# A change to a kernel

A Trainium2 kernel in Tile. Each change is traced through the code before it is run; then its result is given, and at the end why.

## The inputs

From the reference program:

~~~python
D_MODEL = 1024
BATCH = 1
SEQ = 512
DEPTH = 2
CTX_LEN = 256
GRID_W = 64
N_EVEN = (DEPTH + 1) // 2
N_ODD = DEPTH // 2
EPS = 1e-6
MLA_HEADS = 8
QK_NOPE = 64
QK_ROPE = 32
QK_HEAD = QK_NOPE + QK_ROPE
V_HEAD = 64
Q_LORA = 384
KV_LORA = 256
ROPE_BASE = 10000.0
Q_BLOCK = 128
FNET_GROUPS = 4
FNET_GROUP_W = 128
FNET_W = FNET_GROUPS * FNET_GROUP_W
CONF_GROUPS = 4
CONF_W = 512
CONF_WIDTH = 31
SC_W = 512
SC_WIDTH = 3
D_FF = -(-8 * D_MODEL // (3 * 256)) * 256
EVEN_KV_END = Q_LORA + KV_LORA + QK_ROPE
EVEN_IN = EVEN_KV_END + FNET_W
EVEN_MIX = MLA_HEADS * V_HEAD + FNET_W
ODD_IN = 2 * CONF_W + 3 * SC_W
ODD_MIX = CONF_W + SC_W
kernel_name = 'hybrid_mla_fnet_conformer_shortconv_dit'
_drawn_inputs = setup_inputs
def setup_inputs(seed: int = 0) -> dict:
    key = jax.random.key(seed)
    keys = iter(jax.random.split(key, 40))
    def normal(shape, scale):
        return jax.random.normal(next(keys), shape, jnp.float32) * scale
    def gain(shape):
        return 1.0 + 0.05 * jax.random.normal(next(keys), shape, jnp.float32)
    E, O, L, D = N_EVEN, N_ODD, DEPTH, D_MODEL
    return {
        'x': normal((BATCH, SEQ, D), 1.0),
        'c': normal((BATCH, D), 1.0),
        'ctx': normal((BATCH, CTX_LEN, D), 1.0),
        'c_ctx': normal((D,), 1.0),
        'ada_w': normal((L, D, 6 * D), 0.5 * D ** -0.5),
        'ada_b': normal((L, 6 * D), 0.02),
        'norm1_g': gain((L, D)),
        'norm2_g': gain((L, D)),
        'ffn_w1': normal((L, D, D_FF), D ** -0.5),
        'ffn_w3': normal((L, D, D_FF), D ** -0.5),
        'ffn_w2': normal((L, D_FF, D), D_FF ** -0.5),
        'a_w_in': normal((E, D, EVEN_IN), D ** -0.5),
        'a_q_ln_g': gain((E, Q_LORA)),
        'a_kv_ln_g': gain((E, KV_LORA)),
        'a_w_uq': normal((E, Q_LORA, MLA_HEADS, QK_HEAD), Q_LORA ** -0.5),
        'a_w_uk': normal((E, KV_LORA, MLA_HEADS, QK_NOPE), KV_LORA ** -0.5),
        'a_w_uv': normal((E, KV_LORA, MLA_HEADS, V_HEAD), KV_LORA ** -0.5),
        'a_q_norm_g': gain((E, QK_HEAD)),
        'a_k_norm_g': gain((E, QK_HEAD)),
        'a_w_out': normal((E, EVEN_MIX, D), EVEN_MIX ** -0.5),
        'b_w_in': normal((O, D, ODD_IN), D ** -0.5),
        'b_conf_dw': normal((O, CONF_WIDTH, CONF_W), CONF_WIDTH ** -0.5),
        'b_conf_dw_b': normal((O, CONF_W), 0.02),
        'b_conf_ln_g': gain((O, CONF_W)),
        'b_conf_ln_b': normal((O, CONF_W), 0.02),
        'b_sc_dw': normal((O, SC_WIDTH, SC_W), SC_WIDTH ** -0.5),
        'b_w_out': normal((O, ODD_MIX, D), ODD_MIX ** -0.5),
    }
def setup_inputs(seed=0):
    import zlib
    import numpy as np
    out = dict(_drawn_inputs(seed))
    spreads = {}
    factors = {'ctx': 7.054,
     'c_ctx': 2.785,
     'a_q_ln_g': 8.0,
     'a_kv_ln_g': 8.0,
     'a_w_uq': 3.09,
     'a_w_uk': 3.393,
     'a_q_norm_g': 8.0,
     'a_k_norm_g': 8.0,
     'b_conf_dw_b': 8.0,
     'b_conf_ln_g': 49.45,
     'b_conf_ln_b': 122.67,
     'norm2_g': 5.574}
    for name, (base, spread) in spreads.items():
        noise = np.random.default_rng([zlib.crc32(name.encode()), seed]).standard_normal(out[name].shape)
        drawn = base * np.exp(spread * noise) if base else spread * noise
        out[name] = jnp.asarray(drawn.astype(out[name].dtype))
    for name, factor in factors.items():
        out[name] = (out[name] * factor).astype(out[name].dtype)
    return out
~~~

## The kernel

This version passes the check below.

~~~python
from contextlib import ExitStack
import numpy as np
import concourse.bass as bass
import concourse.tile as tile
from concourse import mybir
from concourse._compat import with_exitstack
F32 = mybir.dt.float32
F32R = mybir.dt.float32r
BF16 = mybir.dt.bfloat16
AF = mybir.ActivationFunctionType
ALU = mybir.AluOpType
AX = mybir.AxisListType
PSUM = bass.MemoryType.PSUM
P = 128
D = 1024
KT = 8
S = 512
HS = 256
CT = 256
NK = CT + S
NH = 8
DH = 96
FF = 22
EPS = 1e-6
SA1, PU, PEC, PEG, PES, RB, TB, AB = 12, 6, 0, 0, 0, 3, 4, 2
W2CHUNKS = ((0, 8), (8, 8), (16, 6))
_VEC = {}
_off = 0
for _n, _w in (
    ("ada_b", 96), ("norm1", 16), ("norm2", 16), ("qln", 3), ("kvln", 2), ("qg", 1), ("kg", 1),
    ("dw", 124), ("dwb", 4), ("lng", 4), ("lnb", 4), ("scdw", 12),
):
    _VEC[_n] = (_off, _w)
    _off += _w
NVEC = _off
@with_exitstack
def tile_dit(
    ctx: ExitStack, tc: tile.TileContext,
    xT, ctxT, cc, ccT, ada, adan, vecs, rows, rope, ident_in, dft128, dftc, dfts,
    w_in0, w_cq, w_uq, w_uk, w_uv, w_out0, w_in1, w_out1, w1, w3, w2, out,
):
    nc = tc.nc
    V, A, G, T = nc.vector, nc.scalar, nc.gpsimd, nc.tensor
    const = ctx.enter_context(tc.tile_pool(name="const", bufs=1))
    units = ctx.enter_context(tc.tile_pool(name="units", bufs=3))
    big = ctx.enter_context(tc.tile_pool(name="big", bufs=1))
    tmp = ctx.enter_context(tc.tile_pool(name="tmp", bufs=4))
    sm = ctx.enter_context(tc.tile_pool(name="sm", bufs=2))
    pp = ctx.enter_context(tc.tile_pool(name="pp", bufs=8, space=PSUM))
    uid = [0]
    def nm(base):
        uid[0] += 1
        return f"{base}_{uid[0]}"
    def ps(shape=(P, S)):
        return pp.tile([P, S], F32, tag="ps", name=nm("ps"))
    def t2k(n=S):
        return tmp.tile([P, n], F32, tag="t", bufs=TB, name=nm("t"))
    def slot(i, shape, dt=F32):
        return big.tile(shape, dt, tag=f"S{i}", name=nm(f"s{i}"))
    def f32(ap):
        return ap.bitcast(F32)
    def split(hi, lo, src, eng=None):
        A.copy(hi, src)
        (eng or V).tensor_sub(lo, src, f32(hi))
    def unit(src, n, lo_eng=None, parts=P):
        raw = units.tile([P, 1032], F32, tag="wraw", bufs=RB, name=nm("wraw"))
        hi = units.tile([P, 1032], F32R, tag="whi", name=nm("whi"))
        lo = units.tile([P, 1032], F32R, tag="wlo", name=nm("wlo"))
        nc.sync.dma_start(raw[:, :n], src)
        split(hi[:, :n], lo[:, :n], raw[:, :n], lo_eng)
        return hi, lo
    def mm3(o, wh, wl, ah, al, start, stop):
        T.matmul(o, wh, ah, start=start, stop=False)
        T.matmul(o, wh, al, start=False, stop=False)
        T.matmul(o, wl, ah, start=False, stop=stop)
    X = [const.tile([P, S], F32, name=f"x{k}") for k in range(KT)]
    for k in range(KT):
        nc.sync.dma_start(X[k], xT[k])
    scb = const.tile([P, D], F32, name="scb")
    nc.sync.dma_start(scb, cc[0:1, :].partition_broadcast(P))
    vec = const.tile([P, NVEC], F32, name="vec")
    nc.sync.dma_start(vec, vecs)
    ident = const.tile([P, P], F32, name="ident")
    nc.sync.dma_start(ident, ident_in)
    ones = const.tile([P, P], F32, name="ones")
    V.memset(ones, 1.0)
    nhalf = const.tile([P, 1], F32, name="nhalf")
    V.memset(nhalf, -0.5)
    A.activation(scb, scb, AF.Silu)
    sc2 = const.tile([P, KT, 2], F32, name="sc2")
    nc.sync.dma_start(sc2, ccT)
    A.activation(sc2, sc2, AF.Silu)
    def vc(name, i=0, n=1):
        o = _VEC[name][0]
        return vec[:, o + i:o + i + n]
    def rsqrt_small(dst, src, n):
        G.tensor_tensor(dst, src, nhalf.to_broadcast([P, n]), ALU.pow)
    def ada_tile(dst, src, scv, raw=None, pin=False):
        if raw is None:
            raw = units.tile([P, D], F32, tag="ada", bufs=AB, name=nm("ada"))
            nc.sync.dma_start(raw, src)
        i = V.tensor_tensor_reduce(raw, raw, scv, 1.0, 0.0, ALU.mult, ALU.add, accum_out=dst)
        if pin:
            tc.keep_in_program_order(i)
    mods = {}
    def ada_gp(l, key):
        if key in ("s1", "s2"):
            gp = const.tile([P, KT], F32, name=f"gp_{l}_{key}")
            mods[l, key, "gp"] = gp
            V.scalar_tensor_tensor(gp, mods[l, key][:, 1::2], 1.0, vc("norm1" if key == "s1" else "norm2", l * 8, 8),
                                   ALU.add, ALU.mult)
    def ada_pe(m, base, n, which, then):
        st = {}
        def job(j):
            raw = units.tile([P, D], F32, tag="ada", bufs=AB, name=nm("adan"))
            nc.sync.dma_start(raw, adan[base + j])
            if j % 4 == 0:
                st["p"] = ps()
            o = st["p"][:, 2 * (j % 4):2 * (j % 4) + 2]
            for k in range(KT):
                T.matmul(o, raw[:, k * P:(k + 1) * P], sc2[:, k, :], start=(k == 0), stop=(k == KT - 1))
            if j % 4 == 3:
                V.tensor_add(m[:, j - 3:j + 1], st["p"][:, which:8:2], vc("ada_b", base + j - 3, 4))
            if j == n - 1:
                then()
        return [(lambda j=j: job(j)) for j in range(n)]
    def ada_jobs(l, key, base, n, pin=True, pe=False):
        m = const.tile([P, n], F32, name=f"m_{l}_{key}")
        mods[l, key] = m
        if pe:
            return ada_pe(m, base, n, 0, lambda: ada_gp(l, key))
        jobs = []
        for j in range(n):
            def job(j=j):
                ada_tile(m[:, j:j + 1], ada[l * 48 + base + j], scb, pin=pin)
                if j == n - 1:
                    V.tensor_add(m, m, vc("ada_b", l * 48 + base, n))
                    ada_gp(l, key)
            jobs.append(job)
        return jobs
    bg = []
    def pump(n):
        for _ in range(min(n, len(bg))):
            bg.pop(0)()
    def rstd_1(stat_mms, n, count):
        nt = n // P
        st = ps()
        for t in range(nt):
            stat_mms(st[:, 2 * t:2 * t + 2], t)
        ms = sm.tile([P, 4], F32, tag="ms", name=nm("ms"))
        V.tensor_scalar(ms[:, :nt], st[:, 0:2 * nt:2], 1.0 / count, EPS, ALU.mult, ALU.add)
        r = sm.tile([P, 4], F32, tag="r", name=nm("r"))
        rsqrt_small(r[:, :nt], ms[:, :nt], nt)
        dg = t2k()
        V.tensor_tensor(
            dg[:, :n].rearrange("p (t c) -> p t c", c=P), ident.unsqueeze(1).to_broadcast([P, nt, P]),
            r[:, :nt].unsqueeze(2).to_broadcast([P, nt, P]), ALU.mult)
        return dg
    def rstd_2(dg, n):
        b = ps()
        T.matmul(b[:, :n], ones, dg[:, :n], start=True, stop=True)
        return b
    def acc_stats(acc):
        return lambda o, t: T.matmul(o, acc[:, t * P:(t + 1) * P], ones[:, 0:2], start=True, stop=True)
    def rb_copy(b, n):
        rb = tmp.tile([P, HS], F32, tag="rb", bufs=2, name=nm("rb"))
        A.copy(rb[:, :n], b[:, :n])
        return rb
    def norm_tile(xk, rb, gp, sh, hi, lo):
        n = xk.shape[-1]
        t = t2k()
        V.scalar_tensor_tensor(t[:, :n], xk, gp, rb, ALU.mult, ALU.mult)
        A.activation(hi, t[:, :n], AF.Identity, bias=sh)
        V.scalar_tensor_tensor(lo, t[:, :n], sh, f32(hi), ALU.add, ALU.subtract)
    def alloc_h():
        hh = [slot(0, [P, 4, S], F32R), slot(1, [P, 4, S], F32R)]
        hl = [slot(2, [P, 4, S], F32R), slot(3, [P, 4, S], F32R)]
        return (lambda k, a=0, b=S: hh[k // 4][:, k % 4, a:b]), (lambda k, a=0, b=S: hl[k // 4][:, k % 4, a:b])
    accs = {}
    HALF = ((0, HS), (HS, S))
    class Norm:
        def __init__(self, sq, gp, shcols):
            self.sq, self.gp, self.shcols, self.dg, self.h = sq, gp, shcols, {}, None
        def s1(self, i):
            a, b = HALF[i]
            self.dg[i] = rstd_1(acc_stats(accs[self.sq][:, a:b]), HS, D)
        def s2(self, i):
            if self.h is None:
                self.h = alloc_h()
            hh, hl = self.h
            a, b = HALF[i]
            rb = rb_copy(rstd_2(self.dg[i], HS), HS)
            for k in range(KT):
                norm_tile(X[k][:, a:b], rb, self.gp[:, k:k + 1], self.shcols(k), hh(k, a, b), hl(k, a, b))
    delayed = []
    def later(n, fn):
        delayed.append([n, fn])
    def tick():
        for d in list(delayed):
            d[0] -= 1
            if d[0] <= 0:
                delayed.remove(d)
                d[1]()
    def flush():
        while delayed:
            tick()
    def residual(m, psum, gcol, a, b, sq):
        V.scalar_tensor_tensor(X[m][:, a:b], psum, gcol, X[m][:, a:b], ALU.mult, ALU.add)
        if sq is None:
            return
        if m == 0:
            accs[sq] = tmp.tile([P, S], F32, tag="acc", bufs=1, name=nm("acc"))
            A.activation(accs[sq][:, a:b], X[m][:, a:b], AF.Square)
        else:
            s = t2k()
            A.activation(s[:, a:b], X[m][:, a:b], AF.Square)
            V.tensor_add(accs[sq][:, a:b], accs[sq][:, a:b], s[:, a:b])
    acc0 = tmp.tile([P, S], F32, tag="acc", bufs=1, name="acc0")
    for k in range(KT):
        if k == 0:
            A.activation(acc0, X[0], AF.Square)
        else:
            q = t2k()
            A.activation(q, X[k], AF.Square)
            V.tensor_add(acc0, acc0, q)
    m0 = const.tile([P, 16], F32, name="m0")
    gp0 = const.tile([P, KT], F32, name="gp0")
    h_hi, h_lo = alloc_h()
    wkv = [slot(4 + i, [P, 3, 2, 288], F32R) for i in range(3)]
    wfn = [slot(7 + i, [P, 2, 2, S], F32R) for i in range(4)]
    def wkvt(k, hl, a, b):
        return wkv[k // 3][:, k % 3, hl, a:b]
    kv_ps, kr_ps, fn_ps = [], None, []
    for k in range(KT):
        apair = slot((11, 12, 13)[k % 3], [P, 2, D])
        for s in range(2):
            nc.sync.dma_start(apair[:, s, :], ada[2 * k + s])
            ada_tile(m0[:, 2 * k + s:2 * k + s + 1], None, scb, apair[:, s, :])
        raw = units.tile([P, 1032], F32, tag="wraw", bufs=RB, name=nm("wraw"))
        nc.sync.dma_start(raw[:, :800], w_in0[k])
        split(wkvt(k, 0, 0, 288), wkvt(k, 1, 0, 288), raw[:, :288])
        split(wfn[k // 2][:, k % 2, 0, :], wfn[k // 2][:, k % 2, 1, :], raw[:, 288:800])
        V.tensor_add(m0[:, 2 * k:2 * k + 2], m0[:, 2 * k:2 * k + 2], vc("ada_b", 2 * k, 2))
        V.scalar_tensor_tensor(gp0[:, k:k + 1], m0[:, 2 * k + 1:2 * k + 2], 1.0, vc("norm1", k), ALU.add, ALU.mult)
        if k == 0:
            b = rstd_2(rstd_1(acc_stats(acc0), S, D), S)
            rb0 = tmp.tile([P, S], F32, tag="acc", bufs=1, name="rb0")
            A.copy(rb0, b)
            kv_ps = [ps(), ps()]
            kr_ps = ps()
            fn_ps = [ps() for _ in range(4)]
        norm_tile(X[k], rb0, gp0[:, k:k + 1], m0[:, 2 * k:2 * k + 1], h_hi(k), h_lo(k))
        st, sp = k == 0, k == KT - 1
        for i in range(2):
            mm3(kv_ps[i], wkvt(k, 0, i * P, (i + 1) * P), wkvt(k, 1, i * P, (i + 1) * P), h_hi(k), h_lo(k), st, sp)
        mm3(kr_ps[:32], wkvt(k, 0, 256, 288), wkvt(k, 1, 256, 288), h_hi(k), h_lo(k), st, sp)
        for i in range(4):
            c = slice(i * P, (i + 1) * P)
            mm3(fn_ps[i], wfn[k // 2][:, k % 2, 0, c], wfn[k // 2][:, k % 2, 1, c], h_hi(k), h_lo(k), st, sp)
    kr = const.tile([P, 6, 32], F32, name="kr")
    def kr_tok(p, t0, nt):
        kT = t2k()
        V.tensor_copy(kT[:32, :nt * P], p[:32, :nt * P])
        o = ps()
        for t in range(nt):
            T.transpose(o[:, t * 32:(t + 1) * 32], kT[:32, t * P:(t + 1) * P], ident[:32, :32])
        V.tensor_copy(kr[:, t0:t0 + nt, :].rearrange("p t c -> p (t c)"), o[:, :nt * 32])
    ckv_h = slot(9, [P, 2, NK], F32R)
    ckv_l = slot(10, [P, 2, NK], F32R)
    xf_h = slot(7, [P, 4, S], F32R)
    xf_l = slot(8, [P, 4, S], F32R)
    r_kv = sm.tile([P, 6], F32, tag="r_kv", bufs=1, name="r_kv")
    r_q = sm.tile([P, 4], F32, tag="r_q", bufs=1, name="r_q")
    def evac_lat(psums, n, hi, lo, c0, gname, r_dst, count):
        sqt = []
        for i, p in enumerate(psums):
            q = t2k()
            A.activation(q[:, :n], p[:, :n], AF.Square)
            sqt.append(q)
            g = vc(gname, i)
            A.activation(hi[:, i, c0:c0 + n], p[:, :n], AF.Identity, scale=g)
            V.scalar_tensor_tensor(lo[:, i, c0:c0 + n], p[:, :n], g, f32(hi[:, i, c0:c0 + n]), ALU.mult, ALU.subtract)
        def stats():
            nt = n // P
            st = ps()
            for t in range(nt):
                for i in range(len(psums)):
                    T.matmul(st[:, 2 * t:2 * t + 2], sqt[i][:, t * P:(t + 1) * P], ones[:, 0:2],
                             start=(i == 0), stop=(i == len(psums) - 1))
            ms = sm.tile([P, 4], F32, tag="ms", name=nm("ms"))
            V.tensor_scalar(ms[:, :nt], st[:, 0:2 * nt:2], 1.0 / count, EPS, ALU.mult, ALU.add)
            rsqrt_small(r_dst, ms[:, :nt], nt)
        return stats
    kv_stats = evac_lat(kv_ps, S, ckv_h, ckv_l, CT, "kvln", r_kv[:, 2:6], 256)
    for i in range(4):
        split(xf_h[:, i, :], xf_l[:, i, :], fn_ps[i])
    rp = const.tile([P, 4, 32], F32, name="rp")
    nc.sync.dma_start(rp, rope)
    gq = const.tile([P, 192], F32, name="gq")
    nc.sync.dma_start(gq, rows.partition_broadcast(P))
    tabs = {}
    for nme, o in (("q", 0), ("k", 96)):
        g1t = const.tile([P, 4, 32], F32, name=f"tab1{nme}")
        g2t = const.tile([P, 4, 32], F32, name=f"tab2{nme}")
        def gb(a):
            return gq[:, o + a:o + a + 16].unsqueeze(1).to_broadcast([P, 4, 16])
        V.tensor_mul(g1t[:, :, 0:16], rp[:, :, 0:16], gb(64))
        V.tensor_mul(g1t[:, :, 16:32], rp[:, :, 0:16], gb(80))
        V.tensor_mul(g2t[:, :, 0:16], rp[:, :, 16:32], gb(80))
        V.tensor_mul(g2t[:, :, 16:32], rp[:, :, 16:32], gb(64))
        tabs[nme] = (g1t, g2t)
    def weave(main, *fillers):
        n = len(main)
        done = [0] * len(fillers)
        for i, m in enumerate(main):
            m()
            for j, f in enumerate(fillers):
                upto = -(-(i + 1) * len(f) // n)
                while done[j] < upto:
                    f[done[j]]()
                    done[j] += 1
    if not PEC:
        sccb = slot(14, [P, D])
        nc.sync.dma_start(sccb, cc[1:2, :].partition_broadcast(P))
        A.activation(sccb, sccb, AF.Silu)
    cx = slot(13, [P, KT, CT])
    nc.sync.dma_start(cx, ctxT)
    cm = const.tile([P, 16], F32, name="cm")
    cgp = const.tile([P, KT], F32, name="cgp")
    cst = {}
    def ctx_ada(k, s):
        def f():
            ada_tile(cm[:, 2 * k + s:2 * k + s + 1], ada[2 * k + s], sccb, pin=True)
            if (k, s) == (KT - 1, 1):
                V.tensor_add(cm, cm, vc("ada_b", 0, 16))
                V.scalar_tensor_tensor(cgp, cm[:, 1::2], 1.0, vc("norm1", 0, 8), ALU.add, ALU.mult)
        return f
    def ctx_sq(k):
        def f():
            if k == 0:
                cst["acc"] = tmp.tile([P, S], F32, tag="acc", bufs=1, name="cacc")
                A.activation(cst["acc"][:, :CT], cx[:, 0, :], AF.Square)
            else:
                q = t2k()
                A.activation(q[:, :CT], cx[:, k, :], AF.Square)
                V.tensor_add(cst["acc"][:, :CT], cst["acc"][:, :CT], q[:, :CT])
        return f
    def ctx_s1():
        cst["dg"] = rstd_1(acc_stats(cst["acc"][:, :CT]), CT, D)
    def ctx_s2():
        cst["rb"] = rb_copy(rstd_2(cst["dg"], CT), CT)
    hc_h = slot(11, [P, KT, CT], F32R)
    hc_l = slot(12, [P, KT, CT], F32R)
    def ctx_h(k):
        def f():
            norm_tile(cx[:, k, :], cst["rb"], cgp[:, k:k + 1], cm[:, 2 * k:2 * k + 1], hc_h[:, k, :], hc_l[:, k, :])
        return f
    cq_h = slot(14, [P, 3, S], F32R)
    cq_l = slot(13, [P, 3, S], F32R)
    cq_ps = []
    def cq_unit(i):
        def f():
            wh, wl = unit(w_cq[i], D)
            p = ps()
            for k in range(KT):
                c = slice(k * P, (k + 1) * P)
                mm3(p, wh[:, c], wl[:, c], h_hi(k), h_lo(k), k == 0, k == KT - 1)
            cq_ps.append(p)
        return f
    def cgp_make():
        V.scalar_tensor_tensor(cgp, cm[:, 1::2], 1.0, vc("norm1", 0, 8), ALU.add, ALU.mult)
    if PEC:
        ada_c = ada_pe(cm, 0, 16, 1, cgp_make)
    else:
        ada_c = [ctx_ada(k, s) for k in range(KT) for s in range(2)]
    csq = [ctx_sq(k) for k in range(KT)]
    g1s = ada_jobs(0, "g1", 16, 8, pe=PEG)
    weave([cq_unit(0), lambda: (kv_stats(), kr_tok(kr_ps, 2, 4)), cq_unit(1), cq_unit(2)], g1s)
    def out_half(w_src, half, hi, lo, gcol, sq, nxt=None):
        ust = {}
        def step(m, a, b):
            def f():
                if m // 2 not in ust:
                    ust[m // 2] = unit(w_src[half, m // 2], D)
                wh, wl = ust[m // 2]
                if ("p", m) not in ust:
                    ust["p", m] = ps()
                p = ust["p", m][:, a:b]
                for k in range(4):
                    c = slice(((m % 2) * 4 + k) * P, ((m % 2) * 4 + k + 1) * P)
                    mm3(p, wh[:, c], wl[:, c], hi(k, a, b), lo(k, a, b), k == 0, k == 3)
                residual(m, p, gcol[:, m:m + 1], a, b, sq)
            return f
        if nxt is None:
            return [step(m, 0, S) for m in range(8)]
        steps = [step(m, 0, S) for m in range(4)] + [step(m, 0, HS) for m in range(4, 8)]
        return steps + [step(4, HS, S), lambda: nxt.s1(0), step(5, HS, S), step(6, HS, S), lambda: nxt.s2(0),
                        step(7, HS, S)]
    yf_h = slot(2, [P, 4, S], F32R)
    yf_l = slot(3, [P, 4, S], F32R)
    fst = {}
    def f_load():
        fst["d"] = unit(dft128, 256)
        fst["c"] = unit(dftc, 4 * 258)
        fst["s"] = unit(dfts, 4 * 258)
    def f_a(g, tt):
        def f():
            if tt == 0:
                fst["fa", g] = slot(g % 2, [P, 2, 4, 256], F32R)
            fa = fst["fa", g]
            dh, dl = fst["d"]
            for t in (tt, tt + 1):
                p = ps()
                c = slice(t * P, (t + 1) * P)
                T.matmul(p[:, :256], xf_h[:, g, c], dh[:, :256], start=True, stop=False)
                T.matmul(p[:, :256], xf_h[:, g, c], dl[:, :256], start=False, stop=False)
                T.matmul(p[:, :256], xf_l[:, g, c], dh[:, :256], start=False, stop=True)
                split(fa[:, 0, t, :], fa[:, 1, t, :], p[:, :256])
        return f
    def f_b(g, s):
        def f():
            fa = fst["fa", g]
            bh, bl = fst["cs"[s]]
            p = ps()
            for t in range(4):
                c = slice(t * 258, (t + 1) * 258)
                a = slice(s * P, (s + 1) * P)
                mm3(p[:, :258], fa[:, 0, t, a], fa[:, 1, t, a], bh[:, c], bl[:, c], t == 0, t == 3)
            if s == 0:
                fst["p", g] = p
                return
            pc = fst["p", g]
            q = t2k()
            A.copy(q[:, :258], p[:, :258])
            y = t2k()
            V.tensor_sub(y[:, :257], pc[:, :257], q[:, :257])
            V.tensor_add(y[:, 257:512][:, ::-1], pc[:, 1:256], q[:, 1:256])
            split(yf_h[:, g, :], yf_l[:, g, :], y)
        return f
    fsteps = [f_load]
    for g in range(5):
        for s in range(2):
            if g < 4:
                fsteps.append(f_a(g, 2 * s))
            if g > 0:
                fsteps.append(f_b(g - 1, s))
    cq_stats = evac_lat(cq_ps, S, cq_h, cq_l, 0, "qln", r_q, 384)
    krs = const.tile([P, 6], F32, name="krs")
    krot = const.tile([P, 6, 32], F32, name="krot")
    def kr_prep(t0, nt):
        def f():
            ksq = t2k()
            n = nt * 32
            src = kr[:, t0:t0 + nt, :]
            V.tensor_mul(ksq[:, :n].rearrange("p (t c) -> p t c", c=32), src, src)
            V.reduce_sum(krs[:, t0:t0 + nt], ksq[:, :n].rearrange("p (t c) -> p t c", c=32), axis=AX.X)
            V.tensor_scalar(krs[:, t0:t0 + nt], krs[:, t0:t0 + nt], DH * EPS, None, ALU.add)
            if t0 == 0:
                V.tensor_mul(krot[:, 0:2, :], src, gq[:, 96 + 64:192].unsqueeze(1).to_broadcast([P, 2, 32]))
                return
            k1t, k2t = tabs["k"]
            V.tensor_mul(krot[:, 2:6, :], src, k1t)
            kr2 = t2k()
            kr2v = kr2[:, :128].rearrange("p (t c) -> p t c", c=32)
            V.tensor_mul(kr2v[:, :, 0:16], src[:, :, 16:32], k2t[:, :, 0:16])
            V.tensor_mul(kr2v[:, :, 16:32], src[:, :, 0:16], k2t[:, :, 16:32])
            V.tensor_sub(krot[:, 2:6, 0:16], krot[:, 2:6, 0:16], kr2v[:, :, 0:16])
            V.tensor_add(krot[:, 2:6, 16:32], krot[:, 2:6, 16:32], kr2v[:, :, 16:32])
        return f
    ktok = [None] * 3
    vh = [slot(i, [P, 2, NH, P], F32R) for i in (4, 5, 6)]
    vl = [None] * 2
    kst = {}
    def kv_load():
        kst["uk"] = unit(w_uk, D)
        kst["uv"] = unit(w_uv, D)
        for i in range(3):
            G.memset(f32(vh[i][:, :, :, 64:128]), 1.0)
    def kv_a(t):
        def f():
            tc_ = slice(t * P, (t + 1) * P)
            (ukh, ukl), (uvh, uvl) = kst["uk"], kst["uv"]
            kp = ps()
            for i in range(2):
                c = slice(i * S, (i + 1) * S)
                mm3(kp, ckv_h[:, i, tc_], ckv_l[:, i, tc_], ukh[:, c], ukl[:, c], i == 0, i == 1)
            rc = r_kv[:, t:t + 1]
            q = t2k()
            A.activation(q, kp, AF.Square, scale=rc)
            ss = sm.tile([P, NH], F32, tag="ss", name=nm("ss"))
            V.reduce_sum(ss, q.rearrange("p (h c) -> p h c", c=64), axis=AX.X)
            V.tensor_scalar(ss, ss, krs[:, t:t + 1], 1.0 / DH, ALU.add, ALU.mult)
            rh = sm.tile([P, NH], F32, tag="rh", name=nm("rh"))
            rsqrt_small(rh, ss, NH)
            vp = ps()
            for i in range(2):
                c = slice(i * S, (i + 1) * S)
                mm3(vp, ckv_h[:, i, tc_], ckv_l[:, i, tc_], uvh[:, c], uvl[:, c], i == 0, i == 1)
            vpv = vp.rearrange("p (h c) -> p h c", c=64)
            vhd = vh[t // 2][:, t % 2, :, 0:64]
            A.activation(vhd, vpv, AF.Identity, scale=rc)
            if vl[t // 3] is None:
                vl[t // 3] = slot((0, 1)[t // 3], [P, 3, NH, 64], F32R)
            V.scalar_tensor_tensor(vl[t // 3][:, t % 3], vpv, rc, f32(vhd), ALU.mult, ALU.subtract)
            kst[t] = (kp, rh)
        return f
    def kv_b(t):
        def f():
            kp, rh = kst[t]
            rs = sm.tile([P, NH], F32, tag="rs", name=nm("rs"))
            V.tensor_scalar(rs, rh, r_kv[:, t:t + 1], None, ALU.mult)
            if ktok[t // 2] is None:
                ktok[t // 2] = slot((2, 3, 11)[t // 2], [P, 2, NH, DH])
            kd = ktok[t // 2][:, t % 2]
            V.tensor_mul(kd[:, :, 0:64], kp.rearrange("p (h c) -> p h c", c=64),
                         rs.unsqueeze(2).to_broadcast([P, NH, 64]))
            V.tensor_mul(kd[:, :, 64:96], krot[:, t, :].unsqueeze(1).to_broadcast([P, NH, 32]),
                         rh.unsqueeze(2).to_broadcast([P, NH, 32]))
        return f
    qtok = [None] * 2
    def q_load():
        kst["uq"] = [unit(w_uq[i], 768) for i in range(3)]
    def q_a(t):
        def f():
            uq = kst["uq"]
            tc_ = slice(t * P, (t + 1) * P)
            ss = sm.tile([P, NH], F32, tag="ss", name=nm("ss"))
            qps = []
            for hf in range(2):
                p = ps()
                c = slice(hf * 384, (hf + 1) * 384)
                for i in range(3):
                    mm3(p[:, :384], cq_h[:, i, tc_], cq_l[:, i, tc_], uq[i][0][:, c], uq[i][1][:, c], i == 0, i == 2)
                qps.append(p)
                q = t2k()
                A.activation(q[:, :384], p[:, :384], AF.Square, scale=r_q[:, t:t + 1])
                V.reduce_sum(ss[:, hf * 4:hf * 4 + 4], q[:, :384].rearrange("p (h c) -> p h c", c=DH), axis=AX.X)
            V.tensor_scalar(ss, ss, 1.0 / DH, EPS, ALU.mult, ALU.add)
            rh = sm.tile([P, NH], F32, tag="rh", name=nm("rh"))
            rsqrt_small(rh, ss, NH)
            kst["q", t] = (qps, rh)
        return f
    def q_b(t):
        def f():
            qps, rh = kst["q", t]
            rs = sm.tile([P, NH], F32, tag="rs", name=nm("rs"))
            V.tensor_scalar(rs, rh, r_q[:, t:t + 1], None, ALU.mult)
            if qtok[t // 2] is None:
                qtok[t // 2] = slot((12, 9)[t // 2], [P, 2, NH, DH])
            qd = qtok[t // 2][:, t % 2]
            for hf in range(2):
                V.tensor_mul(qd[:, hf * 4:hf * 4 + 4, :], qps[hf][:, :384].rearrange("p (h c) -> p h c", c=DH),
                             rs[:, hf * 4:hf * 4 + 4].unsqueeze(2).to_broadcast([P, 4, DH]))
            q1t, q2t = tabs["q"]
            r2 = t2k()
            r2v = r2[:, :256].rearrange("p (h c) -> p h c", c=32)
            def tb(tab, a, b):
                return tab[:, t, a:b].unsqueeze(1).to_broadcast([P, NH, b - a])
            V.tensor_mul(r2v[:, :, 0:16], qd[:, :, 80:96], tb(q2t, 0, 16))
            V.tensor_mul(r2v[:, :, 16:32], qd[:, :, 64:80], tb(q2t, 16, 32))
            V.tensor_mul(qd[:, :, 64:96], qd[:, :, 64:96], tb(q1t, 0, 32))
            V.tensor_sub(qd[:, :, 64:80], qd[:, :, 64:80], r2v[:, :, 0:16])
            V.tensor_add(qd[:, :, 80:96], qd[:, :, 80:96], r2v[:, :, 16:32])
        return f
    def ctx_proj():
        kvc_ps = [ps(), ps()]
        krc_ps = ps()
        for i in range(2):
            for k in range(KT):
                mm3(kvc_ps[i][:, :CT], wkvt(k, 0, i * P, (i + 1) * P), wkvt(k, 1, i * P, (i + 1) * P),
                    hc_h[:, k, :], hc_l[:, k, :], k == 0, k == KT - 1)
        for k in range(KT):
            mm3(krc_ps[:32, :CT], wkvt(k, 0, 256, 288), wkvt(k, 1, 256, 288), hc_h[:, k, :], hc_l[:, k, :],
                k == 0, k == KT - 1)
        cst["stats"] = evac_lat(kvc_ps, CT, ckv_h, ckv_l, 0, "kvln", r_kv[:, 0:2], 256)
        cst["kr"] = krc_ps
    def ctx_tail():
        cst["stats"]()
        kr_tok(cst["kr"], 0, 2)
        kr_prep(0, 2)()
    kr_prep(2, 4)()
    hcs = [ctx_h(k) for k in range(KT)]
    g1 = mods[0, "g1"]
    fout = out_half(w_out0, 1, lambda k, a, b: yf_h[:, k, a:b], lambda k, a, b: yf_l[:, k, a:b], g1, None)
    weave(fsteps[:2] + [cq_stats] + fsteps[2:] + fout, csq[:4] + ada_c[:4] + csq[4:] + ada_c[4:8] + [ctx_s1] +
          ada_c[8:12] + [ctx_s2] + ada_c[12:] + hcs)
    kv_load()
    weave([kv_a(2), kv_a(3), kv_b(2), kv_a(4), kv_b(3), ctx_proj, kv_a(5), kv_b(4), ctx_tail, kv_b(5),
           kv_a(0), kv_a(1), kv_b(0), kv_b(1)])
    weave([q_load, q_a(0), q_a(1), q_b(0), q_a(2), q_b(1), q_a(3), q_b(2), q_b(3)])
    kTt = [slot(i, [P, 2, NK], F32R) for i in (10, 13)]
    qTt = slot(14, [P, 2, 2, S], F32R)
    o_t = [slot(7, [P, 2, 2, S], F32R), slot(8, [P, 2, 2, S], F32R)]
    nmx = const.tile([P, 4, 97], F32R, name="nmx")
    identr = const.tile([P, P], F32R, name="identr")
    A.copy(identr, ident)
    G.memset(f32(nmx), 0.0)
    for i in range(2):
        G.memset(f32(kTt[i][96:97, 0, :]), 1.0)
    ost = {}
    def tr_evac(dst, o, n, p, g):
        A.activation(dst[0:96, 0, o:o + n], p[:96, :n], AF.Identity, scale=g)
        V.scalar_tensor_tensor(dst[0:96, 1, o:o + n], p[:96, :n], g, f32(dst[0:96, 0, o:o + n]),
                               ALU.mult, ALU.subtract)
    def a_tr(h):
        def f():
            kT, qT = kTt[h % 2], qTt[:, h % 2]
            p = ps()
            for t in range(4):
                T.transpose(p[:96, t * P:(t + 1) * P], qtok[t // 2][:, t % 2, h, :], ident)
            tr_evac(qT, 0, S, p, vc("qg")[:96])
            for a, n in ((0, 4), (4, 2)):
                p = ps()
                for t in range(n):
                    T.transpose(p[:96, t * P:(t + 1) * P], ktok[(a + t) // 2][:, (a + t) % 2, h, :], ident)
                tr_evac(kT, a * P, n * P, p, vc("kg")[:96])
        return f
    def a_max(h, tp):
        def f():
            kT, qT = kTt[h % 2], qTt[:, h % 2]
            if tp == 0:
                ost["mx", h] = sm.tile([P, 8], F32, tag="mx", name=nm("mx"))
            mx = ost["mx", h]
            pb = ps()
            for s in range(2):
                t = tp * 2 + s
                p = ps()
                T.matmul(p, qT[:96, 0, t * P:(t + 1) * P], kT[:96, 0, 0:S], start=True, stop=True)
                T.matmul(pb[:, s * 256:(s + 1) * 256], qT[:96, 0, t * P:(t + 1) * P], kT[:96, 0, S:NK],
                         start=True, stop=True)
                V.reduce_max(mx[:, t:t + 1], p, axis=AX.X)
            V.reduce_max(mx[:, 4 + 2 * tp:6 + 2 * tp], pb.rearrange("p (s c) -> p s c", c=256), axis=AX.X)
            if tp == 1:
                V.tensor_max(mx[:, 0:4], mx[:, 0:4], mx[:, 4:8])
                V.tensor_scalar(nmx[:, :, 96], mx[:, 0:4], -1.0, None, ALU.mult)
        return f
    def a_row(h):
        def f():
            qT = qTt[:, h % 2]
            p = ps()
            for t in range(4):
                T.matmul(p[:97, t * P:(t + 1) * P], nmx[:, t, :], identr, start=True, stop=True)
            A.copy(qT[96:97, 0, :], p[96:97, :])
        return f
    def a_score(h, tp):
        def f():
            kT, qT = kTt[h % 2], qTt[:, h % 2]
            raw = units.tile([P, 1032], F32, tag="wraw", bufs=RB, name=nm("praw"))
            hi = units.tile([P, 1032], F32R, tag="whi", name=nm("phi"))
            lo = units.tile([P, 1032], F32R, tag="wlo", name=nm("plo"))
            for s in range(2):
                t = tp * 2 + s
                c = slice(t * P, (t + 1) * P)
                p = ps()
                T.matmul(p, kT[:97, 0, c], qT[:97, 0, :], start=True, stop=False)
                T.matmul(p, kT[:96, 0, c], qT[:96, 1, :], start=False, stop=False)
                T.matmul(p, kT[:96, 1, c], qT[:96, 0, :], start=False, stop=True)
                A.activation(raw[:, s * S:(s + 1) * S], p, AF.Exp, scale=float(DH) ** -0.5)
            A.copy(hi[:, :1024], raw[:, :1024])
            V.tensor_sub(lo[:, :1024], raw[:, :1024], f32(hi[:, :1024]))
            ost["p", h, tp] = (hi, lo)
        return f
    def a_av(h, tp):
        def f():
            if tp == 0:
                ost["o", h] = ps()
            p = ost["o", h]
            hi, lo = ost["p", h, tp]
            for s in range(2):
                t = tp * 2 + s
                c = slice(s * S, (s + 1) * S)
                wh = vh[t // 2][:, t % 2, h, :]
                T.matmul(p, wh, hi[:, c], start=(t == 0), stop=False)
                T.matmul(p[:64], vl[t // 3][:, t % 3, h, :], hi[:, c], start=False, stop=False)
                T.matmul(p, wh, lo[:, c], start=False, stop=(t == 5))
            if tp < 2:
                return
            if h % 2 == 0:
                ost["su"] = t2k()
                ost["or"] = t2k()
            su, orw = ost["su"], ost["or"]
            a = 64 * (h % 2)
            A.copy(su[a:a + 64, :], p[64:128, :])
            A.copy(orw[a:a + 64, :], p[0:64, :])
            if h % 2 == 0:
                return
            V.reciprocal(su, su)
            V.tensor_mul(orw, orw, su)
            d = o_t[h // 4]
            j = (h // 2) % 2
            split(d[:, j, 0, :], d[:, j, 1, :], orw)
        return f
    asteps = [a_tr(0), a_tr(1), a_max(0, 0), a_max(0, 1), a_row(0)]
    for h in range(NH + 1):
        if h < NH:
            asteps.append(a_score(h, 0))
        if h > 0:
            asteps.append(a_av(h - 1, 2))
        if h == NH:
            break
        nx = h + 1 < NH
        if nx:
            asteps.append(a_max(h + 1, 0))
        asteps += [a_score(h, 1), a_av(h, 0)]
        if nx:
            asteps.append(a_max(h + 1, 1))
        asteps += [a_score(h, 2), a_av(h, 1)]
        if nx:
            asteps.append(a_row(h + 1))
        if h + 2 < NH:
            asteps.append(a_tr(h + 2))
    s2s = ada_jobs(0, "s2", 24, 16, pe=PES)
    weave(asteps, s2s[:SA1])
    n2_0 = Norm("n2_0", None, None)
    oout = out_half(w_out0, 0, lambda k, a, b: o_t[k // 2][:, k % 2, 0, a:b],
                    lambda k, a, b: o_t[k // 2][:, k % 2, 1, a:b], g1, "n2_0", n2_0)
    weave(oout[:4], s2s[SA1:])
    n2_0.gp, n2_0.shcols = mods[0, "s2", "gp"], lambda k: mods[0, "s2"][:, 2 * k:2 * k + 1]
    for f in oout[4:]:
        f()
    def proj(srcs, nrm, done, first=3, lo_eng=None):
        hh, hl = nrm.h
        n = len(srcs)
        head = [unit(s, D, lo_eng) for s in srcs[:first]]
        pss = [ps() for _ in range(first)]
        def mm(u, k, a, b):
            c = slice(k * P, (k + 1) * P)
            wh, wl = head[u]
            mm3(pss[u][:, a:b], wh[:, c], wl[:, c], hh(k, a, b), hl(k, a, b), k == 0, k == KT - 1)
        for k in range(KT):
            for u in range(first):
                mm(u, k, 0, HS)
            if k == 2:
                nrm.s1(1)
            if k == 5:
                nrm.s2(1)
        for u in range(first):
            for k in range(KT):
                mm(u, k, HS, S)
            done(u, pss[u])
        for i in range(first, n):
            wh, wl = unit(srcs[i], D, lo_eng)
            p = ps()
            for k in range(KT):
                c = slice(k * P, (k + 1) * P)
                mm3(p, wh[:, c], wl[:, c], hh(k), hl(k), k == 0, k == KT - 1)
            done(i, p)
    def ffn(l, nrm, sq_next=None, make_next=None):
        gt = {}
        held = {}
        def done(i, p):
            f = i // 2
            if i % 2 == 0:
                s = t2k()
                A.activation(s, p, AF.Silu)
                held[f] = s
                return
            g = t2k()
            V.tensor_mul(g, p, held.pop(f))
            if f % 2 == 0:
                gt[f // 2] = slot(4 + f // 2, [P, 2, 2, S], F32R)
            d = gt[f // 2]
            split(d[:, f % 2, 0, :], d[:, f % 2, 1, :], g)
            pump(2)
        srcs = []
        for f in range(FF):
            srcs += [w1[l, f], w3[l, f]]
        proj(srcs, nrm, done)
        g2 = mods[l, "g2"]
        for mt in range(KT):
            chunks = [unit(w2[l, mt, :, a:a + n, :], n * P) for a, n in W2CHUNKS]
            p = ps()
            nxt = None
            if mt == KT - 1 and make_next is not None:
                pump(len(bg))
                nxt = make_next()
            for hf, (a, b) in enumerate(((0, S),) if mt < KT - 1 else HALF):
                for ci, ((wh, wl), (k0, n)) in enumerate(zip(chunks, W2CHUNKS)):
                    for kk in range(n):
                        f = k0 + kk
                        c = slice(kk * P, (kk + 1) * P)
                        d = gt[f // 2]
                        mm3(p[:, a:b], wh[:, c], wl[:, c], d[:, f % 2, 0, a:b], d[:, f % 2, 1, a:b], f == 0, f == FF - 1)
                    if nxt is not None and hf == 1 and ci < 2:
                        (nxt.s1, nxt.s2)[ci](0)
                residual(mt, p[:, a:b], g2[:, mt:mt + 1], a, b, sq_next)
                if sq_next is None:
                    nc.sync.dma_start(out[mt, :, a:b], X[mt][:, a:b])
            pump(2)
        return nxt
    bg.extend(ada_jobs(0, "g2", 40, 8))
    bg.extend(ada_jobs(1, "s1", 0, 16))
    bg.extend(ada_jobs(1, "g1", 16, 8))
    bg.extend(ada_jobs(1, "s2", 24, 16))
    bg.extend(ada_jobs(1, "g2", 40, 8))
    n1_1 = ffn(0, n2_0, "n1_1",
               lambda: Norm("n1_1", mods[1, "s1", "gp"], lambda k: mods[1, "s1"][:, 2 * k:2 * k + 1]))
    sc_h = slot(13, [P, 4, S], F32R)
    sc_l = slot(14, [P, 4, S], F32R)
    cf = {}
    st1 = {}
    cq_ = []
    def cpump(n):
        for i in range(n):
            if not cq_:
                return
            q = cq_[i % min(2, len(cq_))]
            q.pop(0)()
            if not q:
                cq_.remove(q)
    def conv_jobs(j, cp):
        acc = ps()
        st1["acc", j] = slot(8 + j, [P, S])
        o = _VEC["dw"][0] + 31 * j
        jobs = []
        for w in range(31):
            def job(w=w):
                wc = vec[:, o + w:o + w + 1]
                if w == 0:
                    A.activation(acc, cp[:, 0:S], AF.Identity, scale=wc, bias=vc("dwb", j))
                else:
                    V.scalar_tensor_tensor(acc if w < 30 else st1["acc", j], cp[:, w:w + S], wc, acc, ALU.mult, ALU.add)
            jobs.append(job)
        jobs.append(lambda: later(2, lambda: ln(j)))
        return jobs
    def ln(j):
        acc = st1["acc", j]
        p = ps()
        T.matmul(p, ones, acc, start=True, stop=True)
        V.scalar_tensor_tensor(acc, p, -1.0 / P, acc, ALU.mult, ALU.add)
        q = t2k()
        A.activation(q, acc, AF.Square)
        def s1():
            dg = rstd_1(acc_stats(q), S, P)
            later(1, lambda: s2(dg))
        def s2(dg):
            V.tensor_mul(acc, acc, rstd_2(dg, S))
            y = t2k()
            A.activation(y, acc, AF.Silu, scale=vc("lng", j), bias=vc("lnb", j))
            cf[j] = slot(4 + j, [P, 2, S], F32R)
            split(cf[j][:, 0, :], cf[j][:, 1, :], y)
        later(1, s1)
    order = [("g", 0), ("a", 0), ("g", 1), ("a", 1), ("g", 2), ("a", 2), ("g", 3), ("a", 3)]
    for j in range(4):
        order += [("c", j), ("x", j), ("b", j)]
    uidx = {"a": 0, "g": 4, "b": 8, "c": 12, "x": 16}
    def done1(i, p):
        kind, j = order[i]
        if kind == "g":
            s = t2k()
            A.activation(s, p, AF.Sigmoid)
            st1["g"] = s
        elif kind == "a":
            cp = slot(4 + j, [P, 542])
            G.memset(cp[:, 0:15], 0.0)
            G.memset(cp[:, 527:542], 0.0)
            V.tensor_mul(cp[:, 15:527], p, st1["g"])
            cq_.append(conv_jobs(j, cp))
        elif kind == "c":
            s = t2k()
            A.copy(s, p)
            st1["c"] = s
        elif kind == "x":
            u = slot(12, [P, 514])
            G.memset(u[:, 0:1], 0.0)
            G.memset(u[:, 513:514], 0.0)
            V.tensor_mul(u[:, 1:513], p, st1["c"])
            o = _VEC["scdw"][0] + 3 * j
            y = t2k()
            V.tensor_scalar(y, u[:, 0:512], vec[:, o:o + 1], None, ALU.mult)
            V.scalar_tensor_tensor(y, u[:, 1:513], vec[:, o + 1:o + 2], y, ALU.mult, ALU.add)
            V.scalar_tensor_tensor(y, u[:, 2:514], vec[:, o + 2:o + 3], y, ALU.mult, ALU.add)
            st1["y"] = y
        else:
            y = t2k()
            V.tensor_mul(y, p, st1["y"])
            split(sc_h[:, j, :], sc_l[:, j, :], y)
        cpump(PU)
        tick()
    proj([w_in1[uidx[k] + j] for k, j in order], n1_1, done1, lo_eng=G)
    g1b = mods[1, "g1"]
    for f in out_half(w_out1, 1, lambda k, a, b: sc_h[:, k, a:b], lambda k, a, b: sc_l[:, k, a:b], g1b, None):
        f()
        cpump(PU)
        tick()
    cpump(200)
    flush()
    n2_1 = Norm("n2_1", mods[1, "s2", "gp"], lambda k: mods[1, "s2"][:, 2 * k:2 * k + 1])
    for f in out_half(w_out1, 0, lambda k, a, b: cf[k][:, 0, a:b], lambda k, a, b: cf[k][:, 1, a:b], g1b, "n2_1", n2_1):
        f()
    ffn(1, n2_1)
def _consts():
    t = np.arange(S)
    inv = (np.float32(10000.0) ** (-np.arange(8, dtype=np.float32) / np.float32(8))).astype(np.float32)
    ang = np.concatenate([(t // 64).astype(np.float32)[:, None] * inv, (t % 64).astype(np.float32)[:, None] * inv], -1)
    rope = np.concatenate([np.cos(ang), np.sin(ang)], -1).astype(np.float32)
    rope = rope.reshape(4, P, 32).transpose(1, 0, 2)
    i = np.arange(P)
    a = 2 * np.pi * np.outer(i, i) / P
    d128 = (np.concatenate([np.cos(a), np.sin(a)], 1) / np.sqrt(P)).astype(np.float32)
    a = 2 * np.pi * (np.outer(np.arange(S), np.arange(258)) % S) / S
    def tok(m):
        return (m / np.sqrt(S)).astype(np.float32).reshape(4, P, 258).transpose(1, 0, 2).reshape(P, 4 * 258)
    return rope, d128, tok(np.cos(a)), tok(np.sin(a)), np.eye(P, dtype=np.float32)
def _unit_cols(w, m):
    k, n = w.shape
    return w.reshape(k // P, P, n // m, m).transpose(2, 1, 0, 3).reshape(n // m, P, (k // P) * m)
def kernel(**inputs):
    import concourse.bacc as _bacc
    from concourse.bass_utils import run_bass_kernel_spmd as _run
    v = {k: np.asarray(a) for k, a in inputs.items()}
    def cols(a):
        return a.reshape(-1, P).T
    ordr = []
    for base in (0, 24):
        for i in range(8):
            ordr += [base + i, base + 8 + i]
        ordr += [base + 16 + i for i in range(8)]
    ada = v["ada_w"].reshape(2, D, 48, P).transpose(0, 2, 3, 1)[:, ordr].reshape(96, P, D)
    ada_b = v["ada_b"].reshape(2, 48, P)[:, ordr].reshape(96, P).T
    one = np.ones(32, np.float32)
    dw = v["b_conf_dw"][0].reshape(31, 4, P).transpose(2, 1, 0).reshape(P, 124)
    scdw = v["b_sc_dw"][0].reshape(3, 4, P).transpose(2, 1, 0).reshape(P, 12)
    def gcol(a):
        return np.concatenate([a[:64], one, one])[:, None]
    vecs = np.concatenate([
        ada_b, cols(v["norm1_g"]), cols(v["norm2_g"]), cols(v["a_q_ln_g"]), cols(v["a_kv_ln_g"]),
        gcol(v["a_q_norm_g"][0]), gcol(v["a_k_norm_g"][0]), dw, cols(v["b_conf_dw_b"]), cols(v["b_conf_ln_g"]),
        cols(v["b_conf_ln_b"]), scdw], 1)
    rope, d128, dftc, dfts, ident = _consts()
    wi = v["a_w_in"][0]
    def out_units(w):
        return w.reshape(2, 4, P, 4, 2, P).transpose(0, 3, 2, 4, 1, 5).reshape(2, 4, P, D)
    arrays = {
        "xT": v["x"][0].T.reshape(8, P, S),
        "ctxT": v["ctx"][0].T.reshape(8, P, CT).transpose(1, 0, 2),
        "cc": np.stack([v["c"][0], v["c_ctx"]]),
        "ccT": np.stack([v["c"][0], v["c_ctx"]]).reshape(2, 8, P).transpose(2, 1, 0),
        "ada": ada,
        "adan": v["ada_w"][0].reshape(8, P, 48, P).transpose(2, 1, 0, 3)[ordr[:40]].reshape(40, P, D),
        "vecs": vecs,
        "rows": np.concatenate([v["a_q_norm_g"], v["a_k_norm_g"]], 1),
        "rope": rope, "ident": ident, "dft128": d128, "dftc": dftc, "dfts": dfts,
        "w_in0": wi[:, 384:].reshape(8, P, 800),
        "w_cq": _unit_cols(wi[:, :384], P),
        "w_uq": v["a_w_uq"][0].reshape(3, P, 768),
        "w_uk": v["a_w_uk"][0].reshape(2, P, 512).transpose(1, 0, 2).reshape(P, 1024),
        "w_uv": v["a_w_uv"][0].reshape(2, P, 512).transpose(1, 0, 2).reshape(P, 1024),
        "w_out0": out_units(v["a_w_out"][0]),
        "w_in1": _unit_cols(v["b_w_in"][0], P),
        "w_out1": out_units(v["b_w_out"][0]),
        "w1": np.stack([_unit_cols(v["ffn_w1"][l], P) for l in range(2)]),
        "w3": np.stack([_unit_cols(v["ffn_w3"][l], P) for l in range(2)]),
        "w2": np.stack([_unit_cols(v["ffn_w2"][l], P).reshape(8, P, FF, P) for l in range(2)]),
    }
    nc = _bacc.Bacc("TRN2", target_bir_lowering=False, num_devices=1)
    feed, args = {}, []
    for name, a in arrays.items():
        a = np.ascontiguousarray(a)
        feed[f"in_{name}"] = a
        args.append(nc.dram_tensor(f"in_{name}", a.shape, mybir.dt.from_np(a.dtype), kind="ExternalInput").ap())
    args.append(nc.dram_tensor("out_0", (8, P, S), F32, kind="ExternalOutput").ap())
    with tile.TileContext(nc) as tc:
        tile_dit(tc, *args)
    r = _run(nc, [feed], core_ids=[0])
    got = np.asarray(r.results[0]["out_0"])
    return np.ascontiguousarray(got.reshape(D, S).T)[None]
~~~

## The check

Each version is built for the chip and then run in the instruction-level simulator with its race detector on. The run must end, and the outputs must be finite and agree with the reference within bounds. A version can fail by a data race, a semaphore race, a deadlock, NaN or inf, wrong values, a read of memory that it has not written, or a refusal by the build. The simulator fills memory that was never written with NaN and refuses most reads of bytes that still belong to an earlier tile. Tile gives a tile its slot at its first write; tiles of one tag take their slots in the order in which the code first writes them, while other ready work may be reordered; a deadlock over slots is found when the kernel is built.

## Change 1, to the kernel above

~~~diff
--- before.py
+++ after.py
@@ -22,7 +22,7 @@
 DH = 96
 FF = 22
 EPS = 1e-6
-SA1, PU, PEC, PEG, PES, RB, TB, AB = 12, 6, 0, 0, 0, 3, 4, 2
+SA1, PU, PEC, PEG, PES, RB, TB, AB = 12, 6, 0, 0, 0, 3, 2, 3
 W2CHUNKS = ((0, 8), (8, 8), (16, 6))
 _VEC = {}
 _off = 0
~~~

### Trace

1. The single hunk rewrites one constant line. TB goes from 4 to 2 and feeds `t2k`: `tmp.tile([P, n], F32, tag="t", bufs=TB, ...)`, shape [128, 512] fp32. AB goes from 2 to 3 and feeds tag "ada", tiles `[P, D]` fp32, in `ada_tile` and `ada_pe`. SA1, PU, PEC, PEG, PES and RB keep their values. No PSUM tag, index or shape moves.

2. Space. A "t" slot is 512 × 4 = 2048 bytes per partition, so two fewer give back 4096. An "ada" slot is 1024 × 4 = 4096 bytes, so one more takes 4096. The net is 0 bytes, so SBUF use equals that of the passing version.

3. AB = 3. Does a third slot open a hazard? Each raw is written by `nc.sync.dma_start(raw, src)` and rewritten in place by one `tensor_tensor_reduce`, which is its last use. With PEC, PEG and PES at 0, `ada_pe` is never entered. A third slot only lets one more load run ahead. Tile derives the waits from the accesses, so this half closes.

4. TB = 2, first trips. `q = t2k()` in the acc0 loop has one Square and one `tensor_add`, so one tile is live at a time. `rstd_1` makes one dg, read by `rstd_2`. `norm_tile` makes one t, finished by the `lo` instruction. Two slots suffice for k = 0, a middle k = 3 and k = 7.

5. `kv_stats = evac_lat(kv_ps, S, ...)`. The loop has len(psums) = 2, so q0 and q1 are written by `A.activation(q[:, :n], p[:, :n], AF.Square)` and kept in `sqt` until `stats()`. Both slots are taken. Does another "t" tile come before `kv_stats()`? The code between makes xf splits, rope tables, ctx allocations and `cq_unit(0)`, with `ada` fillers; none calls `t2k`. Then `(kv_stats(), kr_tok(kr_ps, 2, 4))` reads both before kT in `kr_tok` is written. It fits exactly.

6. `cq_stats = evac_lat(cq_ps, S, cq_h, cq_l, 0, "qln", r_q, 384)`. `cq_ps` gets one entry from each of `cq_unit(0)`, `(1)`, `(2)`, so the loop has three trips. Trip 0: q0 takes one slot once kT's readers are done. Trip 1: q1 takes the other. Trip 2: q2 needs a slot while q0 and q1 are both held in `sqt`.

7. Who frees q0 or q1? Besides its Square, each is read only in `stats`: `T.matmul(st[:, 2 * t:2 * t + 2], sqt[i][:, t * P:(t + 1) * P], ones[:, 0:2], start=(i == 0), stop=(i == len(psums) - 1))`. The order is t = 0: i = 0, 1, 2; then t = 1: i = 0, 1, 2; up to t = 3. The last read of q0 is (3, 0) and of q1 is (3, 1). Both stand behind (0, 2), which reads q2.

8. The circle: q2's Square waits for the release of q0 or q1; that release waits for (3, 0) or (3, 1); those follow (0, 2) into the same st tile; (0, 2) waits for q2's Square. Could reordering open it? It would have to start the groups for t = 1, 2 and 3 in one bank before the t = 0 group is closed. The Trainium skill, page PSUM, says matmuls start and complete in program order, and that a second open group's `first_mm` clears the first group's bits. So such a schedule would break the sum as well. Tile keeps the TensorE writes into the one bank of the st tile in queue order, so the circle stays closed.

9. Could q2 use another slot? Tag "t" has just TB slots and tiles of a tag are first written in code order; in the passing version q0, q1, q2 took three of four, leaving one for `ksq` and `kr2` in `kr_prep(2, 4)()`. Here `ksq` would also queue behind q2.

10. Later places, briefly. `f_b` holds q and y, which is two. `a_av` holds su and orw across an even/odd head pair; the printed attention steps between call no `t2k`. In the odd layer `st1["y"]` lives from "x" to "b" while `ln` makes q and dg, so three may overlap there too. These lie after step 8.

11. Weighing. Nothing reads unwritten bytes or changes arithmetic, and space is equal. The circle over three held "t" tiles in two slots depends on no timing, and it is met before any output is produced. The forecast is a deadlock over slots, found when the kernel is built.

Verdict before the run: it deadlocks (chance of passing: 3 in 100).

### Result

The version deadlocked.

~~~text
DeadlockException: Deadlock detected!
Tile s4_96_670 (needed by I-1215, InstMemset from kernel.py::478) is waiting for a slot of tag 'S4' of pool 'big' (bufs=1); all of that tag's slots are held by s4_12_132.
Tile s5_97_671 (needed by I-1216, InstMemset from kernel.py::478) is waiting for a slot of tag 'S5' of pool 'big' (bufs=1); all of that tag's slots are held by s5_13_133.
Tile s6_98_672 (needed by I-1217, InstMemset from kernel.py::478) is waiting for a slot of tag 'S6' of pool 'big' (bufs=1); all of that tag's slots are held by s6_14_134.
Tile s10_305_1667 (needed by I-1676, InstMemset from kernel.py::599) is waiting for a slot of tag 'S10' of pool 'big' (bufs=1); all of that tag's slots are held by s10_56_467.
Tile s14_65_513 (needed by I-658, InstActivation from kernel.py::281) is waiting for a slot of tag 'S14' of pool 'big' (bufs=1); all of that tag's slots are held by s14_61_504.
Tile t_95_664 (needed by I-665, InstActivation from kernel.py::278) is waiting for a slot of tag 't' of pool 'tmp' (bufs=2); all of that tag's slots are held by t_93_656, t_94_660.
Tile whi_176_1028 (needed by I-1031, InstTensorCopy from kernel.py::63) is waiting for a slot of tag 'whi' of pool 'units' (bufs=3); all of that tag's slots are held by whi_102_684, whi_105_690, whi_108_696.
Tile wraw_198_1161 (needed by I-1164, InstDMACopy from kernel.py::69) is waiting for a slot of tag 'wraw' of pool 'units' (bufs=3); all of that tag's slots are held by wraw_175_1027, wraw_183_1073, wraw_190_1115.
Tile ps_151_906 (needed by I-907, InstMatmult from kernel.py::415) is waiting for a slot of tag 'ps' of pool 'pp' (bufs=8); all of that tag's slots are held by ps_115_722, ps_126_775, ps_132_809, ps_140_848, ps_146_882, ps_70_522, ps_82_585, ps_88_622.
Tile ada_158_940 (needed by I-941, InstDMACopy from kernel.py::101) is waiting for a slot of tag 'ada' of pool 'units' (bufs=3); all of that tag's slots are held by ada_141_861, ada_142_864, ada_149_902.
[cut]
~~~

## Trying a fix

Steps 6 to 8 found it: t_95_664, wanted by I-665, is q2; t_93_656 and t_94_660, holding both slots of tag 't', are q0 and q1. `evac_lat` must hold fewer squares, so that TB = 2 can stay. The message is cut.

~~~diff
--- before.py
+++ after.py
@@ -277,5 +277,8 @@
             q = t2k()
             A.activation(q[:, :n], p[:, :n], AF.Square)
-            sqt.append(q)
+            if i == 0:
+                sqt.append(q)
+            else:
+                V.tensor_add(sqt[0][:, :n], sqt[0][:, :n], q[:, :n])
             g = vc(gname, i)
             A.activation(hi[:, i, c0:c0 + n], p[:, :n], AF.Identity, scale=g)
@@ -285,7 +288,6 @@
             st = ps()
             for t in range(nt):
-                for i in range(len(psums)):
-                    T.matmul(st[:, 2 * t:2 * t + 2], sqt[i][:, t * P:(t + 1) * P], ones[:, 0:2],
-                             start=(i == 0), stop=(i == len(psums) - 1))
+                T.matmul(st[:, 2 * t:2 * t + 2], sqt[0][:, t * P:(t + 1) * P], ones[:, 0:2],
+                         start=True, stop=True)
             ms = sm.tile([P, 4], F32, tag="ms", name=nm("ms"))
             V.tensor_scalar(ms[:, :nt], st[:, 0:2 * nt:2], 1.0 / count, EPS, ALU.mult, ALU.add)
~~~

Only the running sum stays held until `stats`; q1 and q2 pass through the other slot, as do `ksq`, `kr2` and the context squares. Space is unchanged and the sum only rounds in another order. The risk is a later wait at TB = 2: dg of `ctx_s1` beside q and y of `f_b`, or `ln` beside `st1["y"]`. There dg or q is released by matmuls that need no further "t" tile, so a pass is expected. Chance of passing: 85 in 100.

The patched version passed the check.

The run confirms that two "t" slots suffice in the simulator once `evac_lat` holds one running sum; the patched version was not run on a chip. The patch cures the fault and keeps both TB = 2 and AB = 3. It gives up accumulating the squares in PSUM: VectorE adds them instead, rounding in another order. The code shows no other place that must be mended, and the later places named in the forecast passed unchanged.

## Why change 1 failed

The rule that decides the case is in the code and the message: a tag has `bufs` slots, and a tile holds its slot until its last access. A helper may therefore not hold as many tiles as there are slots while their release depends on one more tile of the tag. Before the change, TB = 4 protected these lines: three held squares and one spare slot.

On a chip. The build stops while the instructions are being ordered, so no program exists and nothing reaches a chip.

The trace in hindsight. The trace's forecast was right, and steps 6 to 8 decided it.

Step 6 is false in "q0 takes one slot once kT's readers are done": kT holds only one of the two slots, so q0 can take the other when the `kv_stats` tiles are freed, and q1 can take kT's.

Step 10 is false in its reason that "`ln` makes q and dg, so three may overlap": dg's write depends, through `st`, `ms` and `r`, on every read of q. For one `ln`, q or dg joins `st1["y"]`, which is two. The patched version has those lines with TB = 2 and passed.

The space sum, 4096 freed against 4096 taken, recounts correctly, and AB = 3 passed as step 3 argued. The deadlock bears out step 8: reordering does not open the circle.

To carry over. When a tag's `bufs` is lowered, count for every helper that keeps tiles in a list (here `sqt`) its longest call, and check whether the first release needs a read of the last tile. If the count exceeds `bufs` and the first release needs that read, the build deadlocks; where the tiles are only summed, a running sum lets the helper hold one tile instead of the whole list.
